# A change to a kernel

A Trainium2 kernel in raw Bass. Each change is traced through the code before it is run; then its result is given, and at the end why.

## The inputs

From the reference program:

~~~python
D_MODEL = 1024
BATCH = 1
SEQ = 256
DEPTH = 2
DEC_BATCH = 8
DEC_SEQ = 4
PAST_LEN = 256
PAGE_SIZE = 128
N_HEADS = 8
HEAD_DIM = D_MODEL // N_HEADS
IDX_HEADS = 8
IDX_DIM = 64
IDX_TOPK = 256
IDX_QBLOCK = 64
ATTN_SCALE = HEAD_DIM ** -0.5
ATTN_SPLITS = (N_HEADS * HEAD_DIM,
               2 * N_HEADS * HEAD_DIM,
               3 * N_HEADS * HEAD_DIM,
               3 * N_HEADS * HEAD_DIM + IDX_HEADS * IDX_DIM,
               3 * N_HEADS * HEAD_DIM + IDX_HEADS * IDX_DIM + IDX_DIM)
ATTN_IN = 3 * N_HEADS * HEAD_DIM + IDX_HEADS * IDX_DIM + IDX_DIM + IDX_HEADS
GM_CHUNK = 128
GM_WIDTH = D_MODEL
GM_GROUPS = 8
GM_GROUP_DIM = GM_WIDTH // GM_GROUPS
D_FF = 2816
N_EXPERTS = 8
TOP_K_EXPERTS = 2
D_FF_EXPERT = 3584
N_ATTN_LAYERS = (DEPTH + 1) // 2
N_GMLP_LAYERS = DEPTH // 2
EPS = 1e-6
NEG = -1e30
kernel_name = 'dsa_gmlp_hybrid_step'
~~~

The reference program's inputs, by name, type and shape:

~~~text
x_prompt: float32 [1, 256, 1024]
x_sample: float32 [8, 4, 1024]
cache_k: float32 [1, 20, 128, 8, 128]
cache_v: float32 [1, 20, 128, 8, 128]
cache_kidx: float32 [1, 20, 128, 64]
page_table: int32 [8, 2]
norm_mix: float32 [2, 1024]
norm_ffn: float32 [2, 1024]
attn_w_in: float32 [1, 1024, 3656]
attn_g_q: float32 [1, 128]
attn_g_k: float32 [1, 128]
attn_g_kidx: float32 [1, 64]
attn_w_out: float32 [1, 1024, 1024]
gm_w_in: float32 [1, 1024, 2048]
gm_ln_g: float32 [1, 1024]
gm_ln_b: float32 [1, 1024]
gm_w_s: float32 [1, 8, 128, 128]
gm_b_s: float32 [1, 8, 128]
gm_w_out: float32 [1, 1024, 1024]
ffn_w_gate: float32 [1, 1024, 2816]
ffn_w_up: float32 [1, 1024, 2816]
ffn_w_down: float32 [1, 2816, 1024]
moe_w_router: float32 [1, 1024, 8]
moe_w_gate: float32 [1, 8, 1024, 3584]
moe_w_up: float32 [1, 8, 1024, 3584]
moe_w_down: float32 [1, 8, 3584, 1024]
~~~

## The kernel

This version passes the check below. Parts that the changes do not touch are left out, as marked.

~~~python
import itertools
from contextlib import ExitStack
import concourse.bass as bass
from concourse import mybir
from concourse.alu_op_type import AluOpType as ALU
F32 = mybir.dt.float32
F32R = mybir.dt.float32r
I32 = mybir.dt.int32
ACT = mybir.ActivationFunctionType
AX = mybir.AxisListType
P = 128
D = 1024
KD = D // P
NP = 256
NSEQ, TS = 8, 4
NS = NSEQ * TS
T = NP + NS
ROWS = [P, P, NS]
H, HD = 8, 128
IH, ID = 8, 64
PAST = 256
PAGES = PAST // P
WS = PAST + TS
# ... lines 24 to 32 left out
NEG = -1e30
MARK = -3e38
MARKED = -2e38
SCALE = HD ** -0.5
MAXBLK = (T + P - 1) // P
# ... lines 38 to 43 stand in the diff
WD = 3
OW = 3
GATE, UP, DOWN = range(3)
HALF = SLOT // 2
BODY = []
# ... lines 49 to 61 left out
    def add(self, name, consumer):
        self.index[name] = len(self.order)
        self.order.append(consumer)
    def ap(self, name):
        return self.banks[self.index[name] % len(self.banks)]
    def full(self, name):
        return self.full_sem, self.index[name] + 1
    def freed(self, name):
        n = self.index[name]
        who = self.order[n]
        return self.freed_sem[who], self.order[:n + 1].count(who)
    def free_sem(self, name):
        return self.freed_sem[self.order[self.index[name]]]
    def room(self, engine, name):
        n = self.index[name] - len(self.banks)
        if n >= 0:
            who = self.order[n]
            engine.wait_ge(self.freed_sem[who], self.order[:n + 1].count(who))
def build(nc, a, out):
    ctx = ExitStack()
    def sem(name):
        return ctx.enter_context(nc.semaphore(name))
    def sb(name, shape, dt=F32, stack=None):
        return (stack or ctx).enter_context(nc.sbuf_tensor(name, shape, dt))
    def both(name, shape, stack=None):
        with ExitStack() as under:
            bits12 = sb(name + "_r", shape, F32R, stack=under)
        return sb(name, shape, stack=stack), bits12
    rings = [both(f"ring{i}", [P, SLOT]) for i in range(RING - 1)]
    idx = ExitStack()
    qiz = sb("qiz", [P, IH, T], stack=idx)
    qix = sb("qix", [P, NSEQ, IH, TS], stack=idx)
    kisq = sb("kisq", [P, T], stack=idx)
    rls = sb("rls", [P, 2, WS], stack=idx)
    selm4 = sb("selm4", [P, 2, NS, IH], stack=idx)
    idx.close()
    assert IH * T + NSEQ * NS + T + 2 * WS + 2 * NS * IH <= SLOT
# ... lines 99 to 105 stand in the diff
    upper = sb("upper", [P, P])
    iota = sb("iota", [P, P])
    epst = sb("epst", [P, 1])
    sum4 = sb("sum4", [P, NS])
    trunk = ExitStack()
    xT = sb("xT", [P, KD, T], stack=trunk)
    hT, hT_r = both("hT", [P, KD, T], trunk)
# ... lines 113 to 117 left out
    early = ExitStack()
    hE, hE_r = both("hE", [P, KD, T], early)
# ... lines 120 to 132 left out
    selw = sb("selw", [P, 2, NS], stack=early)
    kiT = sb("kiT", [P, T], stack=early)
    kitok = sb("kitok", [P, 3, ID], stack=early)
    sc0 = sb("sc0", [P, P], stack=early)
    sc1 = sb("sc1", [P, NP], stack=early)
    scs = sb("scs", [NS, WS], stack=early)
# ... lines 139 to 143 left out
    rl = big[:].rearrange("p (g c) -> p g c", g=6)
# ... lines 145 to 155 left out
    under = ExitStack()
# ... lines 157 to 160 left out
    sq2 = sb("sq2", [P, 2, T], stack=early)
    rt2 = sb("rt2", [P, 2, T], stack=early)
    qkv = ExitStack()
    wde = sb("wde", [P, WRING, 1024], F32R, stack=qkv)
    qkv.close()
    KT = sb("KT", [P, 2, H, P], stack=early)
    sm = sb("sm", [P, 2, CH], stack=early)
    st = sb("st", [P, 4, 8], stack=early)
    PT = sb("PT", [P, 2, CH], stack=early)
# ... lines 170 to 175 stand in the diff
    kip = sb("kip", [P, NSEQ * PAGES, 2, ID], stack=early)
    early.close()
    dense = ExitStack()
    wd = sb("wd", [P, WD, 1024], F32R, stack=dense)
    hL, hL_r = both("hL", [P, KD, T], dense)
    ffn = ExitStack()
    hh = sb("hh", [P, NFB, T], F32R, stack=ffn)
    hhl, hhl_r = both("hhl", [P, NFB, T], ffn)
# ... lines 184 to 266 left out
    a_full, a_act, a_dve = sem("a_full"), sem("a_act"), sem("a_dve")
    b_full, b_act, b_dve = sem("b_full"), sem("b_act"), sem("b_dve")
    A = Bank(banks[0:6], a_full, {"act": a_act, "dve": a_dve})
    B = Bank(banks[6:8], b_full, {"act": b_act, "dve": b_dve})
    w_in = [sem(f"w_in{i}") for i in range(RING)]
    x_in = [sem(f"x_in{i}") for i in range(3)]
    par_in, pt_in, kip_in, gm_in, wr_in, ws_in = (sem(n) for n in
        ("par_in", "pt_in", "kip_in", "gm_in", "wr_in", "ws_in"))
    const, zeros, chain, achain, pchain = (sem(n) for n in ("const", "zeros", "chain", "achain", "pchain"))
    sq_act, sq_dve, root, h_ready = (sem(n) for n in ("sq_act", "sq_dve", "root", "h_ready"))
# ... lines 277 to 282 stand in the diff
    v_head, v_tail, v_used, o_used = (sem(n) for n in ("v_head", "v_tail", "v_used", "o_used"))
    pair_ok, stat_zero, stat_head = (sem(n) for n in ("pair_ok", "stat_zero", "stat_head"))
    qz_ok = sem("qz_ok")
    stored, kv_stored = sem("stored"), sem("kv_stored")
    ln_ok, lnroot, ws_ok, wsS_ok = (sem(n) for n in ("ln_ok", "lnroot", "ws_ok", "wsS_ok"))
    mk_ok, mix_ok, ln_bad = (sem(n) for n in ("mk_ok", "mix_ok", "ln_bad"))
    moe_zero, neg_m1, ex_ok, sel_ok, items_ok = (sem(n) for n in ("moe_zero", "neg_m1", "ex_ok", "sel_ok", "items_ok"))
    d_head, d_tail, p_tail, d_used = (sem(n) for n in ("d_head", "d_tail", "p_tail", "d_used"))
    h_head, h_tail, hh_head, hh_tail = (sem(n) for n in ("h_head", "h_tail", "hh_head", "hh_tail"))
    q_head, q_tail, q_used = sem("q_head"), sem("q_tail"), sem("q_used")
    usq_ok, usum_ok, r_ok, rk_ok, silu_ok, prod_ok, gelu_ok = (sem(n) for n in
        ("usq_ok", "usum_ok", "r_ok", "rk_ok", "silu_ok", "prod_ok", "gelu_ok"))
    o_head, o_tail, wo_head, wo_tail, wo_used = (sem(n) for n in
        ("o_head", "o_tail", "wo_head", "wo_tail", "wo_used"))
    late_ok, cnt_ok, dup_ok, many = sem("late_ok"), sem("cnt_ok"), sem("dup_ok"), sem("many")
    second_hi = sem("second_hi")
    y_half = sem("y_half")
    hs_ok, gvo_ok, bs_ok = sem("hs_ok"), sem("gvo_ok"), sem("bs_ok")
    ss_zero, ss_ok, ssum_ok, rroot, uT_ok, wrg_ok = (sem(n) for n in
        ("ss_zero", "ss_ok", "ssum_ok", "rroot", "uT_ok", "wrg_ok"))
    t_full, pg_full, ga_full, sc_full = (sem(n) for n in ("t_full", "pg_full", "ga_full", "sc_full"))
    comb_ok, table_set, table_in, from_in, to_in, y_out = (sem(n) for n in
        ("comb_ok", "table_set", "table_in", "from_in", "to_in", "y_out"))
    x_set, z_set, xg_in, z_in, xtok_in = (sem(n) for n in ("x_set", "z_set", "xg_in", "z_in", "xtok_in"))
    end_stored = sem("end_stored")
    gathers, scatters, looks = sem("gathers"), sem("scatters"), sem("looks")
    heTh_ok, xgh_ok, hoh_ok, yh_ok = (sem(n) for n in ("heTh_ok", "xgh_ok", "hoh_ok", "yh_ok"))
    sg_ok, he_ok, heT_ok, xg_ok, pickT_ok, y_ok, pick_ok, sc_ok = (sem(n) for n in
        ("sg_ok", "he_ok", "heT_ok", "xg_ok", "pickT_ok", "y_ok", "pick_ok", "sc_ok"))
    SCORES = {3 + g: g for g in range(6)}
# ... lines 313 to 322 left out
    B.add("ki", "dve")
    B.add("kissq", "act")
    for q in range(4):
        A.add(("kipt", q), "act")
# ... lines 327 to 347 stand in the diff
    for m in range(3):
        for half in range(2):
            A.add(("kt", m, half), ("act", "dve")[half])
    for g in range(2):
# ... lines 352 to 435 left out
        last = min(4 * i + 3, NFB - 1)
# ... lines 437 to 452 left out
    for n, (name, _) in enumerate(stream):
# ... lines 454 to 462 left out
    F0 = len(quarters)
# ... lines 464 to 474 left out
    for n, (tile, _, _) in enumerate(quarters):
        first_of.setdefault(tile, n)
    VQ0 = first_of["v", 0]
    FD0, GU0, GV0, GU4, GO0 = (first_of[t] for t in (("fd", 0, 0), ("gu", 0), ("gv", 0), ("gu", 1), ("go", 0)))
    def in_tile(n, ring=ring):
        tile, kind, q = quarters[n]
        if kind == "rows":
# ... lines 482 to 488 left out
    def its_tails_ready(n):
        return (p_tail, n + 1) if n < F0 else (d_tail, n - F0 + 1)
    def its_heads(n):
        buf = wde[:, n % WRING, :] if n < F0 else wd[:, (n - F0) % WD, :]
# ... lines 493 to 498 stand in the diff
        place = KT[:].rearrange("p a h s -> p (a h s)") if b % 2 == 0 else \
            hE[:].rearrange("p k t -> p (k t)")[:, 0:PAGES * H * P]
        return place.rearrange("p (h g s) -> p h g s", h=H, g=PAGES)
    def of_pair(g, pg, e, part, bank=None):
        if bank is not None:
# ... lines 504 to 553 left out
    def _(sp):
        sp.dma_start(pt_i[0:1, :], a["page_table"].rearrange("(o b) n -> o (b n)", o=1)).then_inc(pt_in, 16)
        for m in range(1, 3):
            src = x_prompt[P * m:P * m + P, :] if m < 2 else x_sample
            sp.dma_start(xin[0:ROWS[m], m, :], src).then_inc(x_in[m], 16)
        for n, (name, _) in enumerate(stream):
            if held_before(n) is not None:
                sp.wait_ge(*stream[held_before(n)][1])
            if n == 1:
                sp.wait_ge(par_in, 16 * 8)
            if n == 3:
                sp.wait_ge(pt_in, 16)
                for j in range(NSEQ * PAGES):
                    pg = sp.value_load(pt_i[0:1, j:j + 1], min_val=0, max_val=n_pool - 1)
# ... lines 568 to 576 stand in the diff
                        sp.wait_ge(*A.freed((group, 2, half)))
                    for m in range(3):
                        sp.dma_start(rows_of(pair, m), rows[0:ROWS[m], m, :]).then_inc(kv_stored, 16)
            s, got = stream_slot(n), w_in[stream_slot(n)]
            if name == "qi":
                sp.dma_start(tile_cols(s, CH), cols(w_att, QI0, CH)).then_inc(got, 16)
            elif name == "kiwi":
                t = tile_cols(s, SMALLW)
                sp.dma_start(t[:, :, 0:ID], cols(w_att, KI0, ID)).then_inc(got, 16)
                sp.dma_start(t[:, :, ID:2 * ID], cols(w_att, KI0, ID)).then_inc(got, 16)
                sp.dma_start(t[:, :, 2 * ID:SMALLW], cols(w_att, WI0, IH)).then_inc(got, 16)
            elif name[0] in ("q", "k", "v"):
                c0 = {"q": Q0, "k": K0, "v": V0}[name[0]] + CH * name[1]
                sp.dma_start(tile_cols(s, CH), cols(w_att, c0, CH)).then_inc(got, 16)
            elif name[0] in ("kp", "vp"):
                for j in range(2 * PAGES):
                    pg = sp.value_load(pt_i[0:1, 4 * name[1] + j:4 * name[1] + j + 1], min_val=0, max_val=n_pool - 1)
                    src = cache[name[0]][bass.ds(pg, 1), :, :].rearrange("o s c -> (o s) c")
                    sp.dma_start(ring[s][:, D * j:D * j + D], src).then_inc(got, 16)
            elif name[0] == "wo":
                sp.dma_start(tile_cols(s, CH), cols(w_o, CH * name[1], CH)).then_inc(got, 16)
            elif name[0] in ("fg", "fu"):
                w = w_fg if name[0] == "fg" else w_fu
                width = min(CH, DFF - CH * name[1])
                sp.dma_start(tile_cols(s, width), cols(w, CH * name[1], width)).then_inc(got, 16)
            elif name[0] == "fd":
                _, half, part = name
# ... lines 604 to 607 left out
            elif name[0] in ("gv", "gu"):
                c0 = (D if name[0] == "gv" else 0) + CH * name[1]
                sp.dma_start(tile_cols(s, CH), cols(w_gi, c0, CH)).then_inc(got, 16)
            elif name[0] == "go":
                sp.dma_start(tile_cols(s, CH), cols(w_go, CH * name[1], CH)).then_inc(got, 16)
        def expert_tile(e, g, kind, c):
            s, got = expert_slot(g), w_in[expert_slot(g)]
            if kind != DOWN:
                w = a["moe_w_gate" if kind == GATE else "moe_w_up"][0]
                src = w[bass.ds(e, 1), :, CH * c:CH * c + CH].rearrange("o (k p) f -> p (o k) f", p=P)
                sp.dma_start(tile_cols(s, CH), src).then_inc(got, 16)
# ... lines 619 to 623 left out
        for g, (kind, c) in enumerate(PRO + BODY):
            if g < RING:
                sp.wait_ge(*stream[N0 + g - RING][1])
            else:
                sp.wait_ge(q_tail, U0 + 2 * (g - RING + 1))
            expert_tile(c // NCH, g, kind, c % NCH)
        sp.wait_ge(items_ok, 1)
        last_item = sp.value_load(cnt_i[0:1, 0:1], min_val=E - 1, max_val=ITEMS - 1)
        def expert_body(i, tiles):
            for t, (kind, c) in enumerate(tiles):
                g = len(PRO) + t
                sp.wait_ge(q_tail, i * HI + (U0 + 2 * (g - RING + 1)))
# ... lines 636 to 639 left out
        sp.wait_ge(sc_ok, 5)
        sp.dma_start(o_y[1][:, 0:CH], xtok[0:NS, 2, 0:CH]).then_inc(end_stored, 16)
        sp.wait_ge(end_stored, 16)
    @block.gpsimd
    def _(pool):
# ... lines 645 to 653 left out
        def select(t, op, fill, base, pattern, cm):
            return nc.gpsimd.affine_select(out=t, in_=t, compare_op=op, fill=fill, base=base, pattern=pattern,
                                           channel_multiplier=cm)
        memsets((ident[:], 0.0), (ones[:], 1.0), (epst[:], EPS))
        select(ident[:], ALU.not_equal, 1.0, 0, [[-1, P]], 1).then_inc(const, 1)
# ... lines 659 to 663 left out
        select(rep8[:].rearrange("k (j h t) -> k j h t", j=4, h=IH), ALU.not_equal, 1.0, 0,
               [[0, 4], [-1, IH], [0, TS]], 1)
        for g in range(2):
            select(selm4[:, g, :, :].rearrange("p (b t) h -> p b t h", t=TS), ALU.not_equal, 1.0, P * g,
                   [[-NS, NSEQ], [-1, TS], [-TS, IH]], 1)
        select(rep32[:].rearrange("k (j q) -> k j q", j=4), ALU.not_equal, 1.0, 0, [[0, 4], [-1, NS]], 1)
        select(rep4[:].rearrange("k (b t) -> k b t", t=TS), ALU.not_equal, 1.0, 0, [[0, NSEQ], [-1, TS]], 1)
        select(bmask[:], ALU.is_ge, 0.0, 0, [[-TS, NSEQ]], 1)
        link(select(vmask3[:], ALU.is_ge, 0.0, 0, [[-1, TS], [-TS, NSEQ]], 1))
        select(bmask[:], ALU.is_ge, 0.0, TS - 1, [[TS, NSEQ]], -1)
        select(vmask3[:], ALU.is_ge, 0.0, TS - 1, [[0, TS], [TS, NSEQ]], -1).then_inc(const, 1)
        pool.wait_ge(kip_in, 16 * NSEQ * PAGES)
        nc.gpsimd.tensor_copy(kip[:, :, 1, :], kip[:, :, 0, :]).then_inc(kip2_ok, 1)
        def tail_of(n):
# ... lines 678 to 691 stand in the diff
        nc.gpsimd.tensor_copy(qz[:, :, 0:TS].rearrange("p (h b) t -> p h b t", h=H),
                              qT[:, :, NP:T].rearrange("p h (b t) -> p h b t", t=TS)).then_inc(qz_ok, 1)
        pool.wait_ge(smask_ok, 2)
        select(sc0[:], ALU.is_ge, NEG, 0, [[-1, P]], 1)
        select(sc1[:], ALU.is_ge, NEG, P, [[-1, NP]], 1).then_inc(masked, 1)
# ... lines 697 to 699 left out
        for part in range(2):
            link(select(pair_pad[:, SEL0:SEL0 + H * NS].rearrange("p (h c) -> p h c", h=H)[:, :, 0:2 * TS]
# ... lines 702 to 708 left out
        select(wsT[:], ALU.is_ge, 0.0, 0, [[0, 8], [1, P]], -1).then_inc(ws_ok, 1)
# ... lines 710 to 719 left out
        last = nc.gpsimd.memset(htok[2 * NS:P, 4, :].bitcast(F32), 0.0)
# ... lines 721 to 752 left out
        for m in range(3):
            pool.dma_start(x_rows[P * m + P:P * m + P + ROWS[m], :], token_rows(m, 0).bitcast(F32)).then_inc(x_set, 16)
# ... lines 755 to 836 left out
    def _(act):
# ... lines 838 to 843 left out
        def copy(dst, src):
            return nc.scalar.activation(dst, src, ACT.Copy)
# ... lines 846 to 850 left out
        def heads_before(stop):
            while split[0] < stop:
# ... lines 853 to 857 left out
                copy(its_heads(n), in_tile(n)).then_inc(d_head, 1)
                split[0] += 1
        def h_heads(ready, seen, src=hL):
            for c in range(KD):
                act.wait_ge(ready, seen + c + 1)
                copy(hT_r[:, c, :], src[:, c, :]).then_inc(h_head, 1)
# ... lines 864 to 869 left out
        act.dma_start(small[34:35, 0:ID], a["attn_g_kidx"]).then_inc(par_in, 16)
        act.dma_start(small[34:35, ID:P], a["attn_g_kidx"]).then_inc(par_in, 16)
# ... lines 872 to 880 left out
        for c in range(KD):
            act.wait_ge(*A.full(("xt", c)))
            copy(xT[:, c, :], A.ap(("xt", c))[:, 0:T]).then_inc(a_act, 1)
# ... lines 884 to 888 left out
        def take_qi(p):
# ... lines 890 to 895 left out
            last.then_inc(a_act, 1)
        take_qi(0)
        act.wait_ge(*B.full(("ssq", 0)))
        nc.scalar.activation(rt[:], B.ap(("ssq", 0))[:, 0:T], ACT.Sqrt, bias=epst[:, 0:1], scale=1.0 / D)\
          .then_inc(b_act, 1)
# ... lines 901 to 903 left out
        heads_before(WRING)
        act.wait_ge(*B.full("ki"))
        nc.scalar.activation(kisq[:], B.ap("ki")[:, 0:T], ACT.Square).then_inc(kisq_ok, 1)
        for q in range(4):
            act.wait_ge(*A.full(("kipt", q)))
            copy(kipT[:, 4 * q:4 * q + 4, :], A.ap(("kipt", q))[:].rearrange("p (a s) -> p a s", a=4)).then_inc(a_act, 1)
        act.wait_ge(*B.full("kissq"))
# ... lines 911 to 942 stand in the diff
                nc.scalar.activation(rt2[:, j % 2, :], B.ap(("qkn", j))[:, 0:T], ACT.Sqrt, bias=epst[:, 0:1],
# ... lines 944 to 950 stand in the diff
        heads_before(F0)
        for m in range(3):
            act.wait_ge(*A.full(("v", m, 0)))
            copy(tok[0:ROWS[m], m, 0:CH], A.ap(("v", m, 0))[0:ROWS[m], :]).then_inc(a_act, 1)
        for m in range(3):
            act.wait_ge(*A.full(("kt", m, 0)))
            copy(ktok[0:ROWS[m], m, 0:CH], A.ap(("kt", m, 0))[0:ROWS[m], :]).then_inc(a_act, 1)
        def exps(u, rows, nh, w):
            act.wait_ge(neg_ok, u + 1)
            for j in range(nh):
                last = nc.scalar.activation(sm[0:rows, u % 2, w * j:w * j + w], sm[0:rows, u % 2, w * j:w * j + w],
                                            ACT.Exp, bias=st[0:rows, 2 * (u % 2), j:j + 1], scale=SCALE,
                                            accum_out=st[0:rows, 2 * (u % 2) + 1, j:j + 1])
            last.then_inc(exp_ok, 1)
        def take_kt(n):
# ... lines 966 to 968 left out
            copy(keys_of(n // 2)[:, 0:4, n % 2, :], A.ap(("ktr", n, 0))[:].rearrange("p (h s) -> p h s", h=4)).then_inc(a_act, 1)
        def value_head(n):
# ... lines 971 to 973 left out
            copy(value_heads(n), value_page(n)).then_inc(v_head, 1)
        def take_pair(i):
# ... lines 976 to 978 left out
            copy(so_sb[:, i % 2, 0:CH], A.ap(("ov", i, 0))[:]).then_inc(a_act, 1)
        def take_probabilities(u):
# ... lines 981 to 983 left out
            copy(PT[:, u % 2, :], A.ap(("pt", u))[:]).then_inc(a_act, 1)
        def take_unit(u):
# ... lines 986 to 988 left out
            copy(hT[:, mine[0]:mine[0] + nh, P * i:P * i + P],
                 A.ap(("o", u))[:, 0:nh * P].rearrange("p (h t) -> p h t", h=nh)).then_inc(a_act, 1)
# ... lines 991 to 1087 left out
        nc.scalar.activation(rk[0:NS, 2:3], sums[0:NS, T + 2 * E:T + 2 * E + 1], ACT.Sqrt, bias=epst[0:NS, 0:1],
                             scale=1.0 / D)
# ... lines 1090 to 1101 left out
        for half in range(2):
            heads_before(GV0 + QU * half + QU + WD)
            for m in range(3):
# ... lines 1105 to 1107 left out
                nc.scalar.activation(gv[0:r, m, CH * half:CH * half + CH], A.ap(("gv", m, half))[0:r, :], ACT.Gelu,
                                     scale=rk[0:r, m:m + 1]).then_inc(a_act, 1)
# ... lines 1110 to 1158 left out
        for half in range(2):
            if half:
                take_xtok(2, 1)
            for m in range(3):
                act.wait_ge(*A.full(("ho", m, half)))
                r = ROWS[m]
                nc.scalar.activation(token_rows(m, 0)[:, CH * half:CH * half + CH], A.ap(("ho", m, half))[0:r, :], ACT.Copy,
                                     scale=rtok[0:r, m:m + 1]).then_inc(hoh_ok, 1)
# ... lines 1167 to 1179 left out
        for m in range(3):
            nc.scalar.activation(ex[0:ROWS[m], m, :], ex[0:ROWS[m], m, :], ACT.Exp, bias=cden[0:ROWS[m], m, 0:1],
                                 scale=rtok[0:ROWS[m], m:m + 1], accum_out=cden[0:ROWS[m], m, 1:2]).then_inc(ex_ok, 1)
# ... lines 1183 to 1194 left out
        def act_body(i, tiles):
# ... lines 1196 to 1221 left out
            for half in range(2):
# ... lines 1223 to 1229 left out
                else:
                    nc.scalar.activation(ysb[:, part], banks[4 + half][:], ACT.Copy,
                                         scale=slots_to[:, 1:2].bitcast(F32))\
# ... lines 1233 to 1244 left out
    def _(dve):
# ... lines 1246 to 1259 left out
        def h_tail_of(c):
            turned[0] += 1
            dve.wait_ge(h_head, turned[0])
            v.tensor_tensor(hL_r[:, c, :], hL[:, c, :], hT_r[:, c, :].bitcast(F32), ALU.subtract).then_inc(h_tail, 1)
        def raw_tail(n, m, heads):
            turned[0] += 1
            dve.wait_ge(h_head, turned[0])
            v.scalar_tensor_tensor(out=hL_r[:, m, :], in0=xT[:, m, :], scalar=gT[:, 8 * n + m:8 * n + m + 1],
                                   in1=heads[:, m, :].bitcast(F32), op0=ALU.mult, op1=ALU.subtract).then_inc(h_tail, 1)
# ... lines 1269 to 1277 left out
        v.tensor_copy(gT[:], A.ap("par")[:, 0:35]).then_inc(a_dve, 1)
# ... lines 1279 to 1293 left out
        def take_qi(p):
# ... lines 1295 to 1300 left out
            last.then_inc(a_dve, 1)
# ... lines 1302 to 1311 left out
        v.tensor_copy(hs[:], hN[:, :, NP:T]).then_inc(hs_ok, 1)
        dve.wait_ge(*A.full("wi"))
        v.tensor_scalar(wi[:], A.ap("wi")[:, 0:2 * IH].rearrange("p (m h) -> p m h", m=2), IH ** -0.5, None, ALU.mult)
        v.tensor_scalar(wiT[:], A.ap("wi")[0:IH, 64:64 + NS], IH ** -0.5, None, ALU.mult).then_inc(a_dve, 1)
        dve.wait_ge(*B.full("ki"))
        for c in range(KD):
            dve.wait_ge(h_head, c + 1)
            v.tensor_tensor(hE_r[:, c, :], hN[:, c, :], hT_r[:, c, :].bitcast(F32), ALU.subtract).then_inc(h_tail, 1)
        dve.wait_ge(*B.freed("kissq"))
        link(v.reciprocal(rt[:], rt[:]))
        v.scalar_tensor_tensor(out=kiT[:], in0=B.ap("ki")[:, 0:T], scalar=gT[:, 34:35], in1=rt[:],
                               op0=ALU.mult, op1=ALU.mult).then_inc(b_dve, 1)
        dve.wait_ge(*A.freed("wi"))
        dve.wait_ge(*A.full("wrep"))
# ... lines 1326 to 1334 stand in the diff
            for i, scx in ((0, sc0), (1, sc1)):
                w = P * (i + 1)
                per = CH // w
# ... lines 1338 to 1344 stand in the diff
                    else:
                        ins = v.scalar_tensor_tensor(out=scx[:], in0=src, scalar=wi[:, i, h:h + 1], in1=scx[:],
                                                     op0=ALU.mult, op1=ALU.add)
                    if h == IH - 1:
                        ins.then_inc(score_ok, 1)
                        dve.wait_ge(score_ok, i + 1)
# ... lines 1351 to 1354 left out
        def rounds():
            for r in range(TOPK_S // 8 + 1):
                last = r == TOPK_S // 8
                link(v.max(m8[0:NS, :], scs[:]))
# ... lines 1359 to 1362 left out
            dve.wait_ge(masked, 1)
# ... lines 1364 to 1368 left out
            v.tensor_scalar(sc0[:], sc0[:], MARKED, NEG, ALU.is_gt, ALU.mult).then_inc(smask_ok, 1)
            v.tensor_scalar(sc1[:], sc1[:], MARKED, NEG, ALU.is_gt, ALU.mult).then_inc(smask_ok, 1)
            link(v.tensor_scalar(scs[:], scs[:], MARKED, NEG, ALU.is_gt, ALU.mult))
            link(v.tensor_tensor(scs[:, PAST:WS], scs[:, PAST:WS], madd_t[:], ALU.min))
            v.tensor_copy(madd_s[:, 0:PAST], scs[:, 0:PAST])
            link(v.tensor_scalar(scs[:, PAST:WS], scs[:, PAST:WS], NEG, None, ALU.subtract))
            own = madd_s[:, PAST:PAST + NS].rearrange("p (b t) -> p b t", t=TS)
            link(v.tensor_tensor(own, scs[:, PAST:WS].unsqueeze(1).broadcast_to([NS, NSEQ, TS]),
                                 bmask[:].unsqueeze(2).broadcast_to([NS, NSEQ, TS]), ALU.mult))
            v.tensor_scalar(madd_s[:, PAST:PAST + NS], madd_s[:, PAST:PAST + NS], NEG, None, ALU.add).then_inc(mk_ok, 1)
            yield
        choosing = itertools.chain(scores(), rounds())
        for n in range(16):
            dve.wait_ge(*B.freed(("qkn", n)))
            link(v.reciprocal(rt2[:, n % 2, :], rt2[:, n % 2, :]))
# ... lines 1384 to 1395 stand in the diff
        for name, dst in (("v", tok), ("kt", ktok)):
            for m in range(3):
                r = ROWS[m]
                dve.wait_ge(*A.full((name, m, 1)))
                v.tensor_copy(dst[0:r, m, CH:D], A.ap((name, m, 1))[0:r, :]).then_inc(a_dve, 1)
        def softmax_in(u, rows, nh, w, bank, mask, freed=a_dve):
            half = sm[0:rows, u % 2, 0:nh * w].rearrange("p (h w) -> p h w", h=nh)
            if u >= 2:
                dve.wait_ge(*A.full(("pt", u - 2) if u - 2 < NU else ("spt", u - 2 - NU)))
            v.tensor_tensor(half, bank[0:rows, 0:nh * w].rearrange("p (h w) -> p h w", h=nh),
                            mask.unsqueeze(1).broadcast_to([rows, nh, w]), ALU.add).then_inc(freed, 1)
            return half
        def softmax_max(u, rows, nh, half, ready):
# ... lines 1409 to 1417 left out
        def take_kt(n):
# ... lines 1419 to 1421 left out
            v.tensor_copy(keys_of(n // 2)[:, 4:8, n % 2, :], A.ap(("ktr", n, 1))[:].rearrange("p (h s) -> p h s", h=4))\
             .then_inc(a_dve, 1)
# ... lines 1424 to 1427 left out
        def take_pair(i):
# ... lines 1429 to 1431 left out
            v.tensor_copy(so_sb[:, i % 2, CH:D], A.ap(("ov", i, 1))[:]).then_inc(a_dve, 1)
        dve.wait_ge(masked, 2)
        for b in range(NSEQ):
            if b == NU:
                dve.wait_ge(*A.full("mrep"))
                v.tensor_copy(maddr[:], A.ap("mrep")[:, 0:PAST + NS]).then_inc(a_dve, 1)
# ... lines 1438 to 1577 left out
        for _ in norming:
# ... lines 1579 to 1756 left out
    def _(pe):
        mm = nc.tensor.matmul
        tr = nc.tensor.transpose
# ... lines 1760 to 1807 left out
        def project_tokens_split(name, half, n0, tails, seen=None):
# ... lines 1809 to 1827 left out
            mm(A.ap((name, 2, half))[0:NS, :], sum4[:], sums[:, 2, CH * half:CH * half + CH], start=True, stop=True)\
                .then_inc(a_full, 1)
        start_counters(pe, q_used)
        pe.wait_ge(const, 1)
        for _ in range(15):
            mm(B.ap(("ssq", 0))[:, 0:P], ones[:], ident[:], start=True, stop=True)
        pe.wait_ge(par_in, 16 * 8)
        tr(A.ap("par")[:, 0:35], small[:], ident[0:35, 0:35]).then_inc(a_full, 1)
        for m in range(3):
            pe.wait_ge(x_in[m], 16)
        for c in range(KD):
# ... lines 1839 to 1842 left out
            last.then_inc(a_full, 1)
# ... lines 1844 to 1851 left out
        for p in range(2):
            project(("qi", p), w3("qi"), P * p, (hg_ready, 1) if p == 0 else None, hE)
            if p == 1:
                B.room(pe, ("ssq", 0))
                pe.wait_ge(sq_dve, 1)
                mm(B.ap(("ssq", 0))[:, 0:T], ones[:], hT[:, 0, :], start=True, stop=True).then_inc(b_full, 1)
        weights("kiwi")
        A.room(pe, "wi")
        for p in range(2, 4):
# ... lines 1861 to 1865 left out
            last.then_inc(a_full, 1)
# ... lines 1867 to 1870 left out
        last.then_inc(a_full, 1)
        read.then_inc(b_full, 1)
        pe.wait_ge(kip2_ok, 1)
        for q in range(4):
            A.room(pe, ("kipt", q))
            for j in range(4):
                last = tr(A.ap(("kipt", q))[:, P * j:P * j + P],
                          kip[:, 4 * q + j, :, :].rearrange("p a d -> p (a d)"), ident[:])
            last.then_inc(a_full, 1)
# ... lines 1880 to 1882 left out
        mm(A.ap("wrep")[:, 0:NS], rep8[:], wiT[:], start=True, stop=True).then_inc(a_full, 1)
        B.room(pe, "kissq")
        pe.wait_ge(kieps_ok, 1)
        mm(B.ap("kissq")[:, 0:T], ident[:], kieps[:], start=True, stop=False)
        pe.wait_ge(kisq_ok, 1)
# ... lines 1888 to 1930 stand in the diff
                    A.room(pe, ("vs", half))
                    weights(("v", half))
                    for c in range(KD):
                        rows = slice(NS * (c % 4), NS * (c % 4) + NS)
                        last = mm(A.ap(("vs", half))[rows, :], hs[:, c, :], w3(("v", half))[:, c, :],
                                  start=(c < 4), stop=(c >= 4), skip_group_check=True)
# ... lines 1937 to 1950 stand in the diff
            for half in range(2):
                to_tokens(("kt", m, half), kT, m, half, A.freed(("qk", 15)))
        pe.wait_ge(*A.freed(("v", 2, 0)))
        pe.wait_ge(*A.freed(("v", 2, 1)))
        def keys_turn(n):
            weights(("kp", n // 4))
            page = ring[slot[("kp", n // 4)]][:, D * (n % 4):D * (n % 4) + D]
            for q in range(2):
                A.room(pe, ("ktr", n, q))
                for j in range(4):
                    h = 4 * q + j
                    last = tr(A.ap(("ktr", n, q))[:, P * j:P * j + P], page[:, P * h:P * h + P], ident[:])
                last.then_inc(a_full, 1)
        def keys_dot(b):
# ... lines 1965 to 1969 left out
            for h in range(H):
                g, rows, q0 = h // 4, slice(NS * (h % 4), NS * (h % 4) + NS), NS * (NSEQ * h + b) - TS * b
# ... lines 1972 to 1975 left out
                if b == NSEQ - 1 and h % 4 == 3:
                    last.then_inc(b_full, 1)
            if b < NSEQ - 1:
                last.then_inc(kt_free, 1)
        def turn_probabilities(u):
# ... lines 1981 to 1984 left out
            last.then_inc(a_full, 1)
        def values_of_unit(u):
# ... lines 1987 to 1994 left out
            last.then_inc(a_full, 1)
# ... lines 1996 to 1998 left out
        for h in range(H):
            rows = slice(NS * (h % 4), NS * (h % 4) + NS)
            mm(B.ap(("ss", h // 4))[rows, PAST:PAST + NS], qT[:, h, NP:T], kT[:, h, NP:T], start=True, stop=False,
               skip_group_check=True)
        for b in range(NSEQ):
            if b == NU:
                A.room(pe, "mrep")
                pe.wait_ge(mk_ok, 1)
                mm(A.ap("mrep")[:, 0:PAST + NS], rep32[:], madd_s[:], start=True, stop=True).then_inc(a_full, 1)
# ... lines 2008 to 2058 left out
        def heads_of_pair(i):
            final = i == NSEQ // 2 - 1
            for h in range(H):
                if h % 4 == 0:
                    pe.wait_ge(*A.freed(("ov", i, h // 4)))
                rows, c0 = slice(NS * (h % 4), NS * (h % 4) + NS), SEL0 + NS * h - 2 * TS * i
# ... lines 2065 to 2069 left out
        for h in range(H):
            rows = slice(NS * (h % 4), NS * (h % 4) + NS)
# ... lines 2072 to 2131 left out
        for half in range(2):
            A.room(pe, ("gvs", half))
            weights(("gv", half))
            for c in range(KD):
                rows = slice(NS * (c % 4), NS * (c % 4) + NS)
# ... lines 2137 to 2171 left out
        def router(chunks):
            for c in chunks:
                pe.wait_ge(*A.freed(("go", c)))
            for c in chunks:
                rows = slice(NS * (c % 4), NS * (c % 4) + NS)
# ... lines 2177 to 2227 left out
        def gather_columns(half, bank):
            for m, low in ((0, 0), (0, 1), (1, 0), (1, 1), (2, 0)):
# ... lines 2230 to 2233 left out
                rows = token_rows(m, low) if m < 2 else htok[:, 4, :]
# ... lines 2235 to 2372 left out
~~~

## The check

Each version is built for the chip and then run in the instruction-level simulator with its race detector on. The run must end, and the outputs must be finite and agree with the reference within bounds. A version can fail by a data race, a semaphore race, a deadlock, NaN or inf, wrong values, a read of memory that it has not written, or a refusal by the build. The simulator fills memory that was never written with NaN and refuses most reads of bytes that still belong to an earlier tile. The race detector takes semaphore waits and drains, with what follows from them, as order. Queue order serves between TensorE's matmuls and transposes, except in the row-tile case below; on another engine it does not order a compute instruction's write after an earlier compute instruction's read, whatever the distance. It also counts as data races, when nothing orders them, two engines on one PSUM bank and 32-partition quadrant, reads included; two matmuls from different row tiles of one tiling mode into one bank and quadrant; and two Pool instructions in which different Q7 cores both read or both write the same 16 partitions, the cores being counted from each operand's start partition. A wait on an engine's compute instruction covers its earlier compute instructions. Most reads of SBUF or PSUM bytes last written under another tensor's name are refused, padding included.

## Change 1, to the kernel above

~~~diff
--- before.py
+++ after.py
@@ -38,6 +38,8 @@
 ITEMS = E * MAXBLK
 FAR = 1000.0
 V_AT = 11
+SQ = 3
+LAG = 2
 QU = 4
 WRING = 4
 NV = 5
@@ -99,7 +101,8 @@
     rings += [both(f"ring{RING - 1}", [P, SLOT])]
     ring, ring_r = zip(*rings)
     ident = sb("ident", [P, P])
-    ones = sb("ones", [P, P])
+    ones_r = sb("ones", [P, P], F32R)
+    ones = ones_r[:].bitcast(F32)
     under = ExitStack()
     hs = sb("hs", [P, KD, NS], stack=under)
     under.close()
@@ -170,6 +173,8 @@
     pt_i = sb("pt_i", [1, NSEQ * PAGES], I32, stack=early)
     under = ExitStack()
     tok = sb("tok", [P, 3, D], stack=under)
+    with ExitStack() as norms:
+        sqs = sb("sqs", [P, 2 * SQ, T], F32R, stack=norms)
     qz = sb("qz", [P, H * NSEQ, NS], stack=under)
     under.close()
     kipT = sb("kipT", [P, NSEQ * PAGES, P], stack=early)
@@ -277,6 +282,7 @@
     par_ok, kisq_ok, kiroot, kiT_ok, kip2_ok, kieps_ok = (sem(n) for n in ("par_ok", "kisq_ok", "kiroot", "kiT_ok", "kip2_ok", "kieps_ok"))
     hg_ready = sem("hg_ready")
     score_ok, masked, smask_ok, selw_ok = (sem(n) for n in ("score_ok", "masked", "smask_ok", "selw_ok"))
+    sqh_ok, sql_ok = sem("sqh_ok"), sem("sql_ok")
     qsq, qroot, qk_ok = (sem(n) for n in ("qsq", "qroot", "qk_ok"))
     neg_ok, exp_ok, p_ok = (sem(n) for n in ("neg_ok", "exp_ok", "p_ok"))
     kt_free, part_used, own_ok = sem("kt_free"), sem("part_used"), sem("own_ok")
@@ -327,21 +333,22 @@
     A.add("wrep", "dve")
     for n in range(16):
         A.add(("qk", n), "dve")
-        if n:
-            B.add(("qkn", n - 1), "act")
+        if n >= LAG:
+            B.add(("qkn", n - LAG), "act")
         if n == 1:
-            A.add("kio", "act")
-            A.add(("iss", 0), "act")
+            B.add("kio", "act")
+            B.add(("iss", 0), "act")
         elif n == 2:
-            A.add(("iss", 1), "act")
+            B.add(("iss", 1), "act")
         elif n == 3:
-            A.add("isel", "dve")
+            B.add("isel", "dve")
         if n in SCORES:
-            A.add(("is", SCORES[n]), "act")
+            B.add(("is", SCORES[n]), "act")
         elif n == V_AT:
             A.add(("vs", 0), "act")
             A.add(("vs", 1), "dve")
-    B.add(("qkn", 15), "act")
+    for n in range(16 - LAG, 16):
+        B.add(("qkn", n), "act")
     for half in range(2):
         for m in range(3):
             A.add(("v", m, half), ("act", "dve")[half])
@@ -493,6 +500,10 @@
         return buf.rearrange("p (c f) -> p c f", c=2 if quarters[n][1] == "rows" else KD)
     def value_page(n, ring=ring):
         return ring[slot["vp", n // 4]][:, D * (n % 4):D * (n % 4) + D]
+    def square_head(n):
+        return sqs[:, n % SQ, :]
+    def square_tail(n):
+        return sqs[:, SQ + n % SQ, :]
     def value_heads(n):
         return vh[:, (2, 0, 1, 3, 4)[n % NV], :]
     def keys_of(b):
@@ -568,9 +579,9 @@
                     sp.dma_start(kip[:, j, 0, :], a["cache_kidx"][0][bass.ds(pg, 1), :, :].rearrange("o s d -> (o s) d"))\
                       .then_inc(kip_in, 16)
             if n == RING + 1:
-                sp.wait_ge(*A.full(("is", 5)))
+                sp.wait_ge(*B.full(("is", 5)))
                 sp.wait_ge(*A.freed("wrep"))
-                sp.wait_ge(*A.freed("isel"))
+                sp.wait_ge(*B.freed("isel"))
             if name == ("vp", 3):
                 for group, pair, rows in (("v", o_v, tok), ("kt", o_k, ktok)):
                     for half in range(2):
@@ -678,14 +689,26 @@
             pool.wait_ge(d_head, n + 1)
             nc.gpsimd.tensor_tensor(in_tile(n, ring_r), in_tile(n), its_heads(n).bitcast(F32), ALU.subtract)\
               .then_inc(p_tail, 1)
-        for n in range(VQ0):
+        def low_square(n):
+            if n >= SQ:
+                pool.wait_ge(*B.full(("qkn", n - SQ)))
+            pool.wait_ge(sqh_ok, n + 1)
+            nc.gpsimd.tensor_tensor(square_tail(n), sq2[:, n % 2, :], square_head(n).bitcast(F32), ALU.subtract)\
+              .then_inc(sql_ok, 1)
+        for n in range(WRING):
             tail_of(n)
-        pool.wait_ge(score_ok, 2)
-        select(sc0[:], ALU.is_ge, NEG, 0, [[-1, P]], 1)
-        select(sc1[:], ALU.is_ge, NEG, P, [[-1, NP]], 1).then_inc(masked, 1)
-        pool.wait_ge(*A.full(("vs", 1)))
-        for n in range(VQ0, F0):
+        for n in range(16):
+            low_square(n)
+            if n == VQ0 - WRING:
+                pool.wait_ge(*A.full(("vs", 1)))
+            tail_of(n + WRING)
+            if n == 12:
+                pool.wait_ge(score_ok, 2)
+                select(sc0[:], ALU.is_ge, NEG, 0, [[-1, P]], 1)
+                select(sc1[:], ALU.is_ge, NEG, P, [[-1, NP]], 1).then_inc(masked, 1)
+        for n in range(VQ0 + WRING, F0):
             tail_of(n)
+        pool.wait_ge(*B.full(("qkn", 15)))
         pool.wait_ge(*A.freed(("kipt", 3)))
         memsets((qz[:], 0.0))
         pool.wait_ge(*A.freed(("qk", H - 1)))
@@ -911,32 +934,36 @@
         nc.scalar.activation(rt[:], B.ap("kissq")[:, 0:T], ACT.Sqrt, scale=1.0 / P).then_inc(b_act, 1)
         def take_indexer(n):
             if n == 1:
-                act.wait_ge(*A.full("kio"))
-                kio = A.ap("kio")[:, 0:3 * P].rearrange("p (m d) -> p m d", m=3)
+                act.wait_ge(*B.full("kio"))
+                kio = B.ap("kio")[:, 0:3 * P].rearrange("p (m d) -> p m d", m=3)
                 copy(kitok[:, 0:2, :], kio[:, 0:2, 0:ID])
-                copy(kitok[0:NS, 2, :], kio[0:NS, 2, 0:ID]).then_inc(a_act, 1)
+                copy(kitok[0:NS, 2, :], kio[0:NS, 2, 0:ID]).then_inc(b_act, 1)
             if n in (1, 2):
                 g = n - 1
-                act.wait_ge(*A.full(("iss", g)))
-                nc.scalar.activation(rls[:, g, :], A.ap(("iss", g))[:, 0:WS], ACT.Relu, scale=ID ** -0.5)\
-                  .then_inc(a_act, 1)
+                act.wait_ge(*B.full(("iss", g)))
+                nc.scalar.activation(rls[:, g, :], B.ap(("iss", g))[:, 0:WS], ACT.Relu, scale=ID ** -0.5)\
+                  .then_inc(b_act, 1)
             elif n in SCORES:
                 g = SCORES[n]
                 act.wait_ge(h_tail, KD)
-                act.wait_ge(*A.full(("is", g)))
-                nc.scalar.activation(rl[:, g, :], A.ap(("is", g))[:], ACT.Relu, scale=ID ** -0.5).then_inc(a_act, 1)
+                act.wait_ge(*B.full(("is", g)))
+                nc.scalar.activation(rl[:, g, :], B.ap(("is", g))[:], ACT.Relu, scale=ID ** -0.5).then_inc(b_act, 1)
             elif n == V_AT:
                 act.wait_ge(*A.full(("vs", 0)))
                 copy(tok[:, 2, 0:CH], A.ap(("vs", 0))[:]).then_inc(a_act, 1)
-        for n in range(17):
+        for n in range(16 + LAG):
             if n < 16:
                 act.wait_ge(*A.full(("qk", n)))
                 if n >= 2:
-                    act.wait_ge(*B.full(("qkn", n - 2)))
+                    act.wait_ge(sql_ok, n - 1)
                 nc.scalar.activation(sq2[:, n % 2, :], A.ap(("qk", n))[:, 0:T], ACT.Square).then_inc(qsq, 1)
+                if n >= SQ:
+                    act.wait_ge(*B.full(("qkn", n - SQ)))
+                act.wait_ge(qsq, n + 1)
+                copy(square_head(n), sq2[:, n % 2, :]).then_inc(sqh_ok, 1)
                 heads_before(n + 1 + WRING)
-            if n >= 1:
-                j = n - 1
+            if n >= LAG:
+                j = n - LAG
                 act.wait_ge(*B.full(("qkn", j)))
                 if j >= 2:
                     act.wait_ge(*A.freed(("qk", j - 2)))
@@ -944,7 +971,7 @@
                                      scale=1.0 / HD).then_inc(b_act, 1)
             take_indexer(n)
             if n == 9:
-                act.wait_ge(*A.freed("kio"))
+                act.wait_ge(*B.freed("kio"))
                 for m in range(3):
                     store(rows_of(o_ki, m), kitok[0:ROWS[m], m, :])
         nc.scalar.activation(rt[0:1, 0:1], epst[0:1, 0:1], ACT.Exp)
@@ -1326,9 +1353,9 @@
         v.tensor_tensor(selw[:, 0, :], selm[:, 0, :], A.ap("wrep")[:, 0:NS], ALU.mult)
         v.tensor_tensor(selw[:, 1, :], selm[:, 1, :], A.ap("wrep")[:, 0:NS], ALU.mult).then_inc(a_dve, 1)
         def take_sample_scores():
-            dve.wait_ge(*A.full("isel"))
-            v.tensor_copy(scs[:], A.ap("isel")[0:NS, 0:WS]).then_inc(a_dve, 1)
-            dve.wait_ge(*A.freed("isel"))
+            dve.wait_ge(*B.full("isel"))
+            v.tensor_copy(scs[:], B.ap("isel")[0:NS, 0:WS]).then_inc(b_dve, 1)
+            dve.wait_ge(*B.freed("isel"))
             link(v.tensor_tensor(scs[:, PAST:WS], scs[:, PAST:WS], vmask[:], ALU.mult))
             link(v.tensor_tensor(scs[:, PAST:WS], scs[:, PAST:WS], madd_t[:], ALU.add))
         def scores():
@@ -1338,7 +1365,7 @@
                 for h in range(IH):
                     g, j = (h // per, h % per) if i == 0 else (2 + h // per, h % per)
                     if j == 0:
-                        dve.wait_ge(*A.freed(("is", g)))
+                        dve.wait_ge(*B.freed(("is", g)))
                     src = rl[:, g, w * j:w * j + w]
                     if h == 0:
                         ins = v.tensor_scalar(scx[:], src, wi[:, i, h:h + 1], None, ALU.mult)
@@ -1384,12 +1411,12 @@
             dst, g = (qT, 32) if n < 8 else (kT, 33)
             v.scalar_tensor_tensor(out=dst[:, n % 8, :], in0=A.ap(("qk", n))[:, 0:T], scalar=gT[:, g:g + 1],
                                    in1=rt2[:, n % 2, :], op0=ALU.mult, op1=ALU.mult).then_inc(a_dve, 1)
-            if n == 3:
+            if n == 3 - LAG:
                 take_sample_scores()
             if n == V_AT:
                 dve.wait_ge(*A.full(("vs", 1)))
                 v.tensor_copy(tok[:, 2, CH:D], A.ap(("vs", 1))[:]).then_inc(a_dve, 1)
-            for _ in range(0 if n < 4 else 1 if n < 9 else 2):
+            for _ in range(0 if n < 4 - LAG else 1 if n < 9 else 2):
                 next(choosing, None)
         for _ in choosing:
             pass
@@ -1888,43 +1915,43 @@
         mm(B.ap("kissq")[:, 0:T], ones[:], kisq[:], start=False, stop=True).then_inc(b_full, 1)
         def indexer(n):
             if n == 1:
-                A.room(pe, "kio")
+                B.room(pe, "kio")
                 pe.wait_ge(*B.freed("ki"))
                 for m in range(3):
-                    last = tr(A.ap("kio")[0:ROWS[m], P * m:P * m + P], kiT[:, P * m:P * m + ROWS[m]], ident[:])
-                last.then_inc(a_full, 1)
+                    last = tr(B.ap("kio")[0:ROWS[m], P * m:P * m + P], kiT[:, P * m:P * m + ROWS[m]], ident[:])
+                last.then_inc(b_full, 1)
                 pe.wait_ge(*A.freed(("qi", 2)))
                 pe.wait_ge(*A.freed(("qi", 3)))
             if n in (1, 2):
                 g = n - 1
-                A.room(pe, ("iss", g))
+                B.room(pe, ("iss", g))
                 for j in range(4):
                     b = 4 * g + j
-                    rows = A.ap(("iss", g))[NS * j:NS * j + NS, :]
+                    rows = B.ap(("iss", g))[NS * j:NS * j + NS, :]
                     q = qix[:, b, :, :].rearrange("p h t -> p (h t)")
                     pe.wait_ge(*A.freed(("kipt", b // 2)))
                     mm(rows[:, 0:PAST], q, kipT[:, 2 * b:2 * b + 2, :].rearrange("p a s -> p (a s)"),
                        start=True, stop=True)
                     last = mm(rows[:, PAST:WS], q, kiT[:, NP + TS * b:NP + TS * b + TS], start=True, stop=True)
-                last.then_inc(a_full, 1)
+                last.then_inc(b_full, 1)
             if n == 3:
-                A.room(pe, "isel")
+                B.room(pe, "isel")
                 pe.wait_ge(*A.freed("wrep"))
                 for g in range(2):
-                    pe.wait_ge(*A.freed(("iss", g)))
-                    last = mm(A.ap("isel")[0:NS, 0:WS], selw[:, g, :], rls[:, g, :], start=(g == 0), stop=(g == 1))
-                last.then_inc(a_full, 1)
+                    pe.wait_ge(*B.freed(("iss", g)))
+                    last = mm(B.ap("isel")[0:NS, 0:WS], selw[:, g, :], rls[:, g, :], start=(g == 0), stop=(g == 1))
+                last.then_inc(b_full, 1)
             if n in SCORES:
                 g = SCORES[n]
-                A.room(pe, ("is", g))
+                B.room(pe, ("is", g))
                 i = 0 if g < 2 else 1
                 w = P * (i + 1)
                 per = CH // w
                 for j in range(per):
                     h = (g if i == 0 else g - 2) * per + j
-                    last = mm(A.ap(("is", g))[:, w * j:w * j + w], qiz[:, h, P * i:P * i + P], kiT[:, 0:w],
+                    last = mm(B.ap(("is", g))[:, w * j:w * j + w], qiz[:, h, P * i:P * i + P], kiT[:, 0:w],
                               start=True, stop=True)
-                last.then_inc(a_full, 1)
+                last.then_inc(b_full, 1)
             if n == V_AT:
                 pe.wait_ge(hs_ok, 1)
                 for half in range(2):
@@ -1937,14 +1964,17 @@
                     last.then_inc(a_full, 1)
         def head_ssq(n):
             B.room(pe, ("qkn", n))
-            pe.wait_ge(qsq, n + 1)
-            mm(B.ap(("qkn", n))[:, 0:T], ones[:], sq2[:, n % 2, :], start=True, stop=True).then_inc(b_full, 1)
+            pe.wait_ge(sqh_ok, n + 1)
+            mm(B.ap(("qkn", n))[:, 0:T], ones_r[:], square_head(n), start=True, stop=False)
+            pe.wait_ge(sql_ok, n + 1)
+            mm(B.ap(("qkn", n))[:, 0:T], ones_r[:], square_tail(n), start=False, stop=True).then_inc(b_full, 1)
         for n in range(16):
             project_split(("qk", n), n, hE_r, 1 if n == 0 else None)
-            if n:
-                head_ssq(n - 1)
+            if n >= LAG:
+                head_ssq(n - LAG)
             indexer(n)
-        head_ssq(15)
+        for n in range(16 - LAG, 16):
+            head_ssq(n)
         for half in range(2):
             project_tokens_split("v", half, VQ0 + QU * half, hE_r)
         for m in range(3):
~~~

### Trace

1. The hunks in order.
- Constants SQ=3, LAG=2.
- `ones` becomes an F32R tensor `ones_r` with an F32 view.
- New `sqs` [P,6,288] F32R, opened after `tok` and closed before `qz`.
- New semaphores `sqh_ok`, `sql_ok`.
- `kio`, `iss`, `isel`, `is` move from Bank A (6 banks) to Bank B (2 banks). `qkn` lags by 2.
- SP waits follow the move.
- Pool gains `low_square`; its tails, `vs` wait and causal selects are reordered, with a new wait before the `qz` memset.
- ACT adds `copy(square_head(n), ...)`, loops to 18 and frees B.
- DVE sample scores move to n==1, and choosing starts at n=2.
- PE sums squares by two F32R matmuls.

2. Where does `sqs` lie? Let `tok` start at X, with 3*1024*4=12288 bytes. `sqs` takes X+12288 to X+19200 (6*288*4=6912), and `qz` takes X+12288 to X+20480. The peak does not grow. After `under.close()`, `kipT` has X..X+8192 and `kip` X+8192..X+16384. So `sqs` shares bytes with `kip` and `qz`, and not with `tok`.

3. Can the first `square_head(0)` hit a live `kip`? PE reads `kip` in the `kipt` transposes. ACT executed `act.wait_ge(*A.full(("kipt", q)))` for q=0..3 before the loop, so those reads ended. The Pool copy into `kip` precedes them through `kip2_ok`. Pool's first `square_tail(0)` waits `sqh_ok`>=1, which carries the same order. At the far end, `pool.wait_ge(*B.full(("qkn", 15)))` stands before `memsets((qz[:], 0.0))`, and `qz` is then wholly written under its own name. Both ends of the lifetime are closed.

4. Reuse inside `sq2` and `sqs`. At n=2, ACT waits `sql_ok`>=1, so Pool has read `sq2[0]`; Pool had waited `sqh_ok`>=1, so ACT's own copy out of it ended as well. The copy waits `qsq`>=n+1, which covers the ACT read after write. At n=3, head slot 0 waits `B.full(("qkn",0))`; PE had waited `sql_ok`>=1 before that stop matmul, so both the PE and Pool reads of slot 0 are over. Pool's tail slot has the same wait. At n=15 the values are `sql_ok`>=14 and `qkn` 12. No gap appears.

5. Are the operands legal? `square_head` and `square_tail` are written by F32R instructions. `ones_r` is filled through an F32 memset of 1.0. The existing `htok[...].bitcast(F32)` memset shows that an F32R tensor may be filled by a memset through such a view, though its later use is left out. Pool's `tensor_tensor` touches only SBUF, all 128 partitions. The group is start=True/stop=False, then start=False/stop=True, in one bank with nothing between. Value: head plus tail restores the square apart from the tail's rounding, so there is no accuracy trouble.

6. B's order, with `kio` at k: kio, iss0, qkn0, iss1, qkn1, isel, is0, qkn2, is1, qkn3, is2, ... is5, qkn7, ... qkn15. PE runs project, `head_ssq(n-2)`, `indexer(n)`: n=1 kio, iss0; n=2 qkn0, iss1; n=3 qkn1, isel, is0. This matches. ACT frees kio, iss0, qkn0, iss1, qkn1, is0, qkn2: the same order, so the b_act counts hold. b_dve gains `isel` after `ki`. Each entry increments `b_full` once, since only the stop matmul of `head_ssq` does.

7. Room with two banks: qkn0 needs kio freed (ACT n=1). iss1 needs iss0 (ACT n=1). qkn1 needs qkn0 (ACT n=2). isel needs iss1 (ACT n=2). is0 needs qkn1 (ACT n=3 Sqrt, before `take_indexer(3)`). qkn2 needs isel, freed by DVE after its n=1, which needs only qkn1 freed. A middle trip, n=8: qkn6 needs qkn5 (ACT n=7), is5 needs is4 (ACT n=7). There is no cycle. If the sample scores had stayed at DVE n=3, DVE would wait for qkn2 while qkn2 waits for isel; the change to `3 - LAG` avoids that.

8. A's rooms: qk_n for n>=6 needs qk_(n-6), and vs0 needs qk6, vs1 qk7, qk12 qk8, qk15 qk11. These are DVE steps already reachable. Each reader of a shared bank is followed by the free that the room wait checks: ACT's Square on qk_n precedes its Sqrt, DVE waits `B.freed(("qkn", n))`, and `a_dve` comes after. The PSUM collision question is thus closed for qk.

9. Pool's tails: 0..3 first, then n+4 for n=0..15 gives 4..19, then VQ0+WRING..F0. With VQ0=16, the `vs` wait falls at n=12 before tail 16, the first in-place change to v's ring tile, so `vs` reads raw weights. ACT's `heads_before(n+5)` gives d_head n+5, just what `tail_of(n+4)` needs. PE's project 4 needs tail 4, which follows low_square(0) and so ACT n=0. That runs through.

10. Can Pool's `score_ok`>=2 at n==12 deadlock? Pool has then done low_square 0..12. DVE n=12 needs qkn12, ACT n=14, `sql_ok`>=13: available. DVE n=13 needs ACT n=15 and `sql_ok`>=14: not available. So the scores must end within DVE n<=12, which offers 7 (n=2..8) plus 8 (n=9..12) = 15 `next` calls. The yields of `scores()` stand in left-out lines after `dve.wait_ge(score_ok, i + 1)`. A yield per head would need 16 calls and hang; a yield per two heads needs 8 and ends at n=9. The deciding lines are left out, and no printed line shows sixteen yields.

11. Do early `next` calls outrun ACT? DVE n=2 follows ACT n=4's Sqrt, and is0 was taken at ACT n=3. A step per pair or per bank needs at most is_(n-2), taken at ACT n+1. This closes for those steps. The later wait on `masked` needs Pool past n=12, whose trips need DVE's qk8; a stall there would need a very short `rounds()`.

12. SP's waits: `B.full(("is",5))` and `B.freed("isel")` still cover the last readers of the `idx` bytes, `qiz` and `rls`. B grows by ten entries, so its later bank parity is unchanged. A loses ten, so its later entries shift banks; `ap` and `room` go by index, while the hand-off to the direct `banks[...]` uses is left out.

13. Forecast: the printed lines close the new buffers, counts and rooms. The riskiest new access is `sqs` over `kip` and `qz`, closed by the `kipt` full waits and `B.full(("qkn", 15))`. The remaining doubt is the step of `scores()` against Pool's wait at n==12, a deadlock if it is one head per call. A pass is the likelier result.

Verdict before the run: it passes the check (chance of passing: 69 in 100).

### Result

The version passed the check.

## Why change 1 passed

A near version read memory that it had not written, or went out of bounds:

~~~text
RuntimeError: Attempt to read data for sbuf tensor ones_r (id: 26) accessed memory that's potentially conflicting with
  - ones (line 87, 
~~~

From that version to this one:

~~~diff
--- before.py
+++ after.py
@@ -102,5 +102,6 @@
     ring, ring_r = zip(*rings)
     ident = sb("ident", [P, P])
-    ones, ones_r = both("ones", [P, P])
+    ones_r = sb("ones", [P, P], F32R)
+    ones = ones_r[:].bitcast(F32)
     under = ExitStack()
     hs = sb("hs", [P, KD, NS], stack=under)
@@ -1411,10 +1412,10 @@
             v.scalar_tensor_tensor(out=dst[:, n % 8, :], in0=A.ap(("qk", n))[:, 0:T], scalar=gT[:, g:g + 1],
                                    in1=rt2[:, n % 2, :], op0=ALU.mult, op1=ALU.mult).then_inc(a_dve, 1)
-            if n == 3:
+            if n == 3 - LAG:
                 take_sample_scores()
             if n == V_AT:
                 dve.wait_ge(*A.full(("vs", 1)))
                 v.tensor_copy(tok[:, 2, CH:D], A.ap(("vs", 1))[:]).then_inc(a_dve, 1)
-            for _ in range(0 if n < 4 else 1 if n < 9 else 2):
+            for _ in range(0 if n < 4 - LAG else 1 if n < 9 else 2):
                 next(choosing, None)
         for _ in choosing:
~~~

The new matmuls read `ones_r[:]` beside `square_head(n)`, while the constant is filled by `memsets((ident[:], 0.0), (ones[:], 1.0), (epst[:], EPS))`. That is where the change could most easily break. Here `ones_r = sb("ones", [P, P], F32R)` is the only tensor and `ones = ones_r[:].bitcast(F32)` is a view of it, so the memset writes `ones_r`'s bytes under the same name that PE reads. PE's `pe.wait_ge(const, 1)` stands before its first use.

The near version had `ones, ones_r = both("ones", [P, P])`. `both` allocates the F32R tensor, closes its stack and allocates a second tensor, which lands in the same bytes. The memset then wrote `ones`, and nothing printed writes `ones_r`. The message says so: a read of `ones_r` conflicts with `ones`. It is cut off and names no reading instruction; likely it is the first `ones_r` matmul in `head_ssq`. The second hunk, `n == 3 - LAG` and `n < 4 - LAG`, has no part in this message: by the counts of step 7 it removes a deadlock that the near version would have met later (not run).

The rule that most reads of bytes last written under another tensor's name are refused is the check's, shown by the message for this read. On a chip the shared bytes would likely hold the same 1.0 (not run). In the kernel before the change `ones` was a single F32 tensor, read under its own name.

The trace in hindsight. The forecast was right. The deciding place, the name under which `ones_r` is written, was touched only in step 1, which notes the F32 view, and in step 5: "`ones_r` is filled through an F32 memset of 1.0". That is the true closing fact, but it was tested as operand legality, and step 13 ranked `sqs` as the riskiest access. The `sqs` bytes, 12288 to 19200, and the ten entries moved to `B` recount as written. Step 10 rested on left-out yields: 7 + 8 = 15 `next` calls fit before Pool's `pool.wait_ge(score_ok, 2)` must be met. The pass settles that `scores()` does not need a sixteenth. It also settles the doubt in step 11 about a short `rounds()` and the bank hand-off left open in step 12, for the simulator only.

To carry over. When a constant gains a second dtype for a new matmul, check whether the two names are one tensor with a `bitcast` view or two allocations over the same bytes, and under which name the fill writes before the first read.
